# A change to a kernel

A Trainium2 kernel in Tile for eight cores. Each change is traced through the code before it is run; then its result is given, and at the end why.

## The reference

~~~python
import jax
import jax.numpy as jnp
from jax import lax
import numpy as np
D_MODEL = 1024
BATCH = 1
SEQ = 512
DEPTH = 2
CHUNK = 64
N_META = 16
N_HEADS_A = 8
HEAD_DIM = 64
D_A = N_HEADS_A * HEAD_DIM
N_IDX_HEADS = 8
IDX_DIM = HEAD_DIM
TOPK_MAX = 256
POOL_WINDOWS = (2, 4, 8, 16)
N_POOL_GROUPS = len(POOL_WINDOWS)
D_B = D_MODEL // 2
POOL_GROUP_DIM = D_B // N_POOL_GROUPS
Q_BLOCK = 128
ROPE_THETA = 10000.0
EPS = 1e-6
NEG_INF = -1e30
IN_WIDTHS = (D_A, HEAD_DIM, HEAD_DIM, D_A, D_B, D_B, N_IDX_HEADS * IDX_DIM, IDX_DIM, N_IDX_HEADS, 2 * D_MODEL)
D_IN = sum(IN_WIDTHS)
kernel_name = 'hybrid_dsa_pool_gated_block'
def rms_norm(x, g):
    xf = x.astype(jnp.float32)
    y = xf * lax.rsqrt(jnp.mean(xf * xf, axis=-1, keepdims=True) + EPS)
    return (y * g.astype(jnp.float32)).astype(x.dtype)
def rope_tables(length, dim):
    inv_freq = 1.0 / (ROPE_THETA ** (jnp.arange(0, dim, 2, dtype=jnp.float32) / dim))
    ang = jnp.arange(length, dtype=jnp.float32)[:, None] * inv_freq[None, :]
    ang = jnp.concatenate([ang, ang], axis=-1)
    return jnp.cos(ang), jnp.sin(ang)
def apply_rope(x, cos, sin):
    half = x.shape[-1] // 2
    xf = x.astype(jnp.float32)
    rot = jnp.concatenate([-xf[..., half:], xf[..., :half]], axis=-1)
    return (xf * cos + rot * sin).astype(x.dtype)
def chunk_id(pos):
    return jnp.where(pos < N_META, 0, 1 + (pos - N_META) // CHUNK)
def indexer_sparse_attention(q, k, v, q_idx, k_idx, w_idx, k_top):
    B, T = q.shape[0], q.shape[1]
    n_blk = -(-T // Q_BLOCK)
    t_pad = n_blk * Q_BLOCK
    def to_blocks(a):
        a = jnp.pad(a, [(0, 0), (0, t_pad - T)] + [(0, 0)] * (a.ndim - 2))
        return jnp.moveaxis(a.reshape((B, n_blk, Q_BLOCK) + a.shape[2:]), 1, 0)
    key_chunk = chunk_id(jnp.arange(T))
    query_chunk = chunk_id(jnp.arange(t_pad)).reshape(n_blk, Q_BLOCK)
    k_idx_f = k_idx.astype(jnp.float32)
    idx_scale = (N_IDX_HEADS ** -0.5) * (IDX_DIM ** -0.5)
    attn_scale = HEAD_DIM ** -0.5
    gather = jax.vmap(lambda table, ids: table[ids])
    def one_block(args):
        qb, qib, wib, qcb = args
        s = jnp.einsum('bqhd,bkd->bqhk', qib.astype(jnp.float32), k_idx_f)
        score = jnp.einsum('bqhk,bqh->bqk', jax.nn.relu(s), wib.astype(jnp.float32) * idx_scale)
        visible = key_chunk[None, :] <= qcb[:, None]
        score = jnp.where(visible[None], score, NEG_INF)
        _, sel = lax.top_k(score, k_top)
        valid = key_chunk[sel] <= qcb[None, :, None]
        kg = gather(k, sel)
        vg = gather(v, sel)
        logits = jnp.einsum('bqhd,bqkd->bqhk', qb, kg).astype(jnp.float32) * attn_scale
        logits = jnp.where(valid[:, :, None, :], logits, NEG_INF)
        p = jax.nn.softmax(logits, axis=-1).astype(vg.dtype)
        return jnp.einsum('bqhk,bqkd->bqhd', p, vg)
    out = lax.map(one_block, (to_blocks(q), to_blocks(q_idx), to_blocks(w_idx), query_chunk))
    return jnp.moveaxis(out, 0, 1).reshape(B, t_pad, N_HEADS_A, HEAD_DIM)[:, :T]
def multiscale_pool(u, pool_w, pool_b, pool_s):
    B, T, C = u.shape
    G = POOL_GROUP_DIM
    uf = u.astype(jnp.float32)
    cs = jnp.concatenate([jnp.zeros((B, 1, C), jnp.float32), jnp.cumsum(uf, axis=1)], axis=1)
    t1 = jnp.arange(1, T + 1, dtype=jnp.float32)
    means = []
    for g, w in enumerate(POOL_WINDOWS):
        csg = cs[..., g * G:(g + 1) * G]
        lag = jnp.concatenate([jnp.zeros((B, w, G), jnp.float32), csg[:, :T + 1 - w]], axis=1)
        cnt = jnp.minimum(t1, float(w))
        means.append((csg[:, 1:] - lag[:, 1:]) / cnt[None, :, None])
    pooled = (jnp.concatenate(means, axis=-1) - uf).astype(u.dtype).reshape(B, T, N_POOL_GROUPS, G)
    mixed = jnp.einsum('btgc,gcd->btgd', pooled, pool_w) + pool_b.reshape(N_POOL_GROUPS, G)
    return mixed.reshape(B, T, C) * pool_s
def hybrid_layer(x, norm_g, w_in, qn_g, kn_g, pool_w, pool_b, pool_s, w_a, w_b, w_out, cos, sin, k_top):
    B, T, _ = x.shape
    h = rms_norm(x, norm_g)
    proj = jnp.einsum('btd,de->bte', h, w_in)
    q, k, v, gate_a, u_b, gate_b, q_idx, k_idx, w_idx, merge = jnp.split(
        proj, np.cumsum(IN_WIDTHS)[:-1].tolist(), axis=-1)
    cos_h, sin_h = cos[:, None, :], sin[:, None, :]
    q = apply_rope(rms_norm(q.reshape(B, T, N_HEADS_A, HEAD_DIM), qn_g), cos_h, sin_h)
    k = apply_rope(rms_norm(k, kn_g), cos, sin)
    q_idx = apply_rope(q_idx.reshape(B, T, N_IDX_HEADS, IDX_DIM), cos_h, sin_h)
    k_idx = apply_rope(k_idx, cos, sin)
    attn = indexer_sparse_attention(q, k, v, q_idx, k_idx, w_idx, k_top).reshape(B, T, D_A)
    y_a = jnp.einsum('bte,ed->btd', attn * jax.nn.silu(gate_a), w_a)
    pooled = multiscale_pool(u_b, pool_w, pool_b, pool_s)
    y_b = jnp.einsum('bte,ed->btd', pooled * jax.nn.silu(gate_b), w_b)
    g_a, g_b = jnp.split(jax.nn.sigmoid(merge), 2, axis=-1)
    return x + jnp.einsum('btd,de->bte', g_a * y_a + g_b * y_b, w_out)
def setup_float32(seed: int = 0) -> dict:
    key = jax.random.key(0)
    ks = jax.random.split(key, 12)
    def nrm(k, shape, scale):
        return scale * jax.random.normal(k, shape, jnp.float32)
    return {
        'x': nrm(ks[0], (BATCH, SEQ, D_MODEL), 1.0),
        'meta_tokens': nrm(ks[1], (N_META, D_MODEL), 1.0),
        'norm_gain': 1.0 + nrm(ks[2], (DEPTH, D_MODEL), 0.05),
        'w_in': nrm(ks[3], (DEPTH, D_MODEL, D_IN), D_MODEL ** -0.5),
        'q_norm_gain': 1.0 + nrm(ks[4], (DEPTH, HEAD_DIM), 0.05),
        'k_norm_gain': 1.0 + nrm(ks[5], (DEPTH, HEAD_DIM), 0.05),
        'pool_w': nrm(ks[6], (DEPTH, N_POOL_GROUPS, POOL_GROUP_DIM, POOL_GROUP_DIM), POOL_GROUP_DIM ** -0.5),
        'pool_b': nrm(ks[7], (DEPTH, D_B), 0.02),
        'pool_scale': 1.0 + nrm(ks[8], (DEPTH, D_B), 0.1),
        'w_branch_a': nrm(ks[9], (DEPTH, D_A, D_MODEL), D_A ** -0.5),
        'w_branch_b': nrm(ks[10], (DEPTH, D_B, D_MODEL), D_B ** -0.5),
        'w_out': nrm(ks[11], (DEPTH, D_MODEL, D_MODEL), D_MODEL ** -0.5),
    }
def reference_float32(x, meta_tokens, norm_gain, w_in, q_norm_gain, k_norm_gain, pool_w, pool_b, pool_scale,
              w_branch_a, w_branch_b, w_out):
    B, S, _ = x.shape
    k_top = min(TOPK_MAX, S // 4)
    meta = jnp.broadcast_to(meta_tokens.astype(x.dtype)[None], (B, N_META, D_MODEL))
    h = jnp.concatenate([meta, x], axis=1)
    T = S + N_META
    cos, sin = rope_tables(T, HEAD_DIM)
    for l in range(DEPTH):
        h = hybrid_layer(h, norm_gain[l], w_in[l], q_norm_gain[l], k_norm_gain[l], pool_w[l], pool_b[l],
                         pool_scale[l], w_branch_a[l], w_branch_b[l], w_out[l], cos, sin, k_top)
    return h[:, N_META:]
_drawn_inputs = setup_float32
def setup_float32(seed=0):
    import zlib
    import numpy as np
    out = dict(_drawn_inputs(seed))
    spreads = {}
    factors = {'q_norm_gain': 8.0, 'k_norm_gain': 8.0, 'pool_b': 6.016}
    for name, (base, spread) in spreads.items():
        noise = np.random.default_rng([zlib.crc32(name.encode()), seed]).standard_normal(out[name].shape)
        drawn = base * np.exp(spread * noise) if base else spread * noise
        out[name] = jnp.asarray(drawn.astype(out[name].dtype))
    for name, factor in factors.items():
        out[name] = (out[name] * factor).astype(out[name].dtype)
    return out
def setup_inputs():
    return {k: jnp.asarray(v).astype(jnp.bfloat16) for k, v in setup_float32(0).items()}
def reference(**inputs):
    out = reference_float32(**{k: v.astype(jnp.float32) for k, v in inputs.items()})
    return jax.tree.map(lambda v: v.astype(jnp.bfloat16), out)
~~~

## The kernel

This version passes the check below. Parts that the changes do not touch are left out, as marked.

~~~python
import ml_dtypes
import numpy as np
from concourse import mybir
import concourse.bass as bass
from concourse.dve_ops import TENSOR_TENSOR_REDUCE_ADD_MIN
BF = mybir.dt.bfloat16
F16 = mybir.dt.float16
F32 = mybir.dt.float32
F32R = mybir.dt.float32r
A = mybir.AluOpType
AF = mybir.ActivationFunctionType
GROUPS = [list(range(8))]
NT = 80
EPS = 1e-6
NR = 11
def input_shard_spec():
# ... lines 17 to 23 stand in the diff
        cos, sin = np.cos(ang).astype(np.float32).T, np.sin(ang).astype(np.float32).T
        tab[c, :, 0:80] = np.concatenate([cos, cos, cos, cos], 0)
        tab[c, :, 80:160] = np.concatenate([sin, sin, sin, sin], 0)
        for half in range(2):
            own = (64 * np.arange(8)[:, None] + 32 * half + np.arange(32)[None, :]).reshape(-1)
# ... lines 29 to 36 stand in the diff
    pair = (q[:, None] == q[None, :]).astype(np.float32)
    rot = np.zeros((128, 128), np.float32)
    for b in (0, 64):
        for d in range(32):
            rot[b + d + 32, b + d] = -1.0
            rot[b + d, b + d + 32] = 1.0
    rotd = np.zeros((128, 128), np.float32)
    rotd[0:64, 0:64] = rotd[0:64, 64:128] = rot[0:64, 0:64]
    sel_a, sel_b = pair.copy(), pair.copy()
    sel_a[64:], sel_b[:64] = 0.0, 0.0
    swd = np.zeros((128, 128), np.float32)
    swd[0:64] = sel_a[0:64][np.arange(64) ^ 32]
    return np.concatenate([ident, sel_a, rot, rotd, swd, sel_b], 1).astype(ml_dtypes.bfloat16)
def _pool_table():
    inv = np.zeros((4, 16), np.float32)
    for g, w in enumerate((2, 4, 8, 16)):
        inv[g] = w / np.minimum(np.arange(1, 17), w)
    return np.broadcast_to(inv.reshape(1, 64), (128, 64)).astype(np.float32)
def kernel(tc, ins, outs):
# ... lines 56 to 60 left out
    pid_sp = nc.sync.partition_id()
    pid_g = nc.gpsimd.partition_id()
    with (
        tc.sbuf_pool(name="const", bufs=1) as cst,
# ... lines 65 to 68 left out
        tc.psum_pool(name="lg", bufs=2) as plg,
        tc.manual_schedule(),
    ):
        V, S, P, T = nc.vector, nc.scalar, nc.gpsimd, nc.tensor
        w_in = ins["w_in"]
        def pj(shape, dt=F32):
            return ppj.tile(shape, dt, name="pj", tag="pj")
        def lg(shape):
            return plg.tile(shape, F32, name="lg", tag="lg")
        xr = cst.tile([NT, 1024], BF, name="xr")
        nc.sync.dma_start(out=xr[0:64, :], in_=ins["x"][0])
        gb = cst.tile([128, 768], BF, name="gb")
        S.dma_start(out=gb[:], in_=gtab[:, :])
        nc.sync.dma_start(out=xr[64:80, :], in_=ins["meta_tokens"][:, :])
        sv0 = cst.tile([16, 128], BF, name="sv0")
        S.dma_start(out=sv0[:], in_=ins["norm_gain"].rearrange("l (k p) -> (l k) p", p=128))
        sg4 = cst.tile([4, 64], BF, name="sg4")
        def wsrc(l, a, b):
            return w_in[l].rearrange("(k p) n -> p k n", p=128)[:, :, a if b is None else slice(a, b)]
        W = [dict(), dict()]
        def load_w(l, key, gated=True):
            d = W[l]
            def dma(o, i):
                if gated:
                    P.memset(o[0:1, 0, 0:1], 0.0)
                nc.sync.dma_start(out=o, in_=i)
            if key == "I":
                t = wp.tile([128, 8, 584], BF, name="WI")
                dma(t[:, 0:4, :], wsrc(l, 2176, 2760)[:, 0:4, :])
                dma(t[:, 4:8, :], wsrc(l, 2176, 2760)[:, 4:8, :])
            elif key == "Q":
                t = wp.tile([128, 8, 640], BF, name="WQ")
                dma(t[:, :, 512:640], wsrc(l, 512, 640))
                dma(t[:, :, 0:512], wsrc(l, 0, 512))
            elif key == "U":
                t = wp.tile([128, 8, 512], BF, name="WU")
                dma(t[:], wsrc(l, 1152, 1664))
            elif key == "G":
                t = wp.tile([128, 8, 384], BF, name="WG")
                dma(t[:, :, 0:128], wsrc(l, bass.ds(pid_sp * 128 + (pid_sp >> 2) * 512 + 640, 128), None))
                dma(t[:, :, 128:384], wsrc(l, bass.ds(pid_sp * 256 + 2760, 256), None))
            elif key == "A":
                t = wp.tile([128, 4, 1024], BF, name="WA")
                dma(t[:], ins["w_branch_a"][l].rearrange("(k p) n -> p k n", p=128))
            elif key == "B":
                t = wp.tile([128, 4, 1024], BF, name="WB")
                dma(t[:], ins["w_branch_b"][l].rearrange("(k p) n -> p k n", p=128))
            elif key == "O":
                t = wp.tile([128, 8, 1024], BF, name="WO")
                for hf in range(2):
                    s = slice(512 * hf, 512 * hf + 512)
# ... lines 120 to 134 stand in the diff
        invt = cst.tile([128, 64], F32, name="invt")
        onesr = cst.tile([128, 128], F32R, name="onesr")
        V.memset(onesr[:].bitcast(F32), 1.0 / 1024.0)
        blkr = cst.tile([128, 128], F32R, name="blkr")
        V.memset(blkr[:].bitcast(F32), 0.0)
        V.memset(blkr[0:64, 0:64].bitcast(F32), 1.0 / 64.0)
        V.memset(blkr[64:128, 64:128].bitcast(F32), 1.0 / 64.0)
        ones1 = cst.tile([128, 1], F32, name="ones1")
        V.memset(ones1[:], 1.0)
        neg = cst.tile([128, 1], F32, name="neg")
        V.memset(neg[:], -1.0)
        mm = cst.tile([128, 16 * NR - 126], F32, name="mm")
        V.memset(mm[:], -1e29)
        epsc = cst.tile([128, 2], F32, name="epsc")
        V.memset(epsc[:, 0:1], EPS)
        V.memset(epsc[:, 1:2], float(np.log(0.125)))
        zer = cst.tile([128, 512], BF, name="zer")
        V.memset(zer[:], 0.0)
        def pe_busy(n):
            t = lg([128, 512])
# ... lines 155 to 161 left out
        QI = cst.tile([128, 4, 2, 64], F16, name="QI")
        U = cst.tile([128, 4, 112], F32, name="U")
        P.memset(U[:], 0.0)
        send = wk.tile([128, 128], F32, name="send")
        P.memset(send[64:128, 64:96], 0.0)
        idb, sel = gb[:, 0:128], (gb[:, 128:256], gb[:, 640:768])
        gf = cst.tile([128, 640], F32, name="gf")
# ... lines 169 to 171 left out
        cosT, sinT, vmask = ct[:, 0:80], ct[:, 80:160], ct[:, 160:424]
        id16 = cst.tile([128, 128], F16, name="id16")
        vec = cst.tile([128, 40], F32, name="vec")
        ps = pj([128, 16], BF)
# ... lines 176 to 178 left out
        for hf in range(2):
            ps = pj([128, 4, NT], BF)
# ... lines 181 to 185 left out
        g4 = cst.tile([64, 4], F32, name="g4")
        def small_vectors(step):
            if step == 1:
# ... lines 189 to 193 left out
            ps = pj([64, 4], BF)
            T.transpose(ps[:], sg4[:], idb[0:4, 0:4])
            V.tensor_copy(g4[:], ps[:])
        css = []
        def scaled_tables(l):
            cs = cst.tile([128, 4, NT], F32, name=f"cs{l}")
            for i in (1, 0):
                for j, tab in enumerate((cosT, sinT)):
                    col = 32 + 4 * i + 2 * j + l
                    P.tensor_scalar(out=cs[:, 2 * i + j, :], in0=tab, scalar1=vec[:, col : col + 1], scalar2=None, op0=A.mult)
            css.append(cs)
        def bc(ap, n):
# ... lines 206 to 219 stand in the diff
            s = halves[hf]
            S.activation(out=sq[:, s, :], in_=src, func=AF.Square)
            V.tensor_tensor(out=xg[:, s, :], in0=src, in1=vec[:, 8 * l + 4 * hf : 8 * l + 4 * hf + 4].unsqueeze(2).broadcast_to([128, 4, NT]), op=A.mult)
        def norm_tiles():
            sq = wk.tile([128, 8, NT], F32R, name="sq", tag="LS")
            xg = wk.tile([128, 8, NT], F32, name="xg", tag="t25b")
            return sq, xg
        sq, xg = norm_tiles()
        for hf in range(2):
            norm_half(hf, xp[hf][:], 0, sq, xg)
        for l in range(2):
            last = l == 1
            Wl = W[l]
            nt = 64 if last else NT
# ... lines 234 to 239 left out
            S.activation(out=rstd[:], in_=rstd[:], func=AF.Exp, scale=-0.5)
            if l == 0:
                V.tensor_copy(gf[:], gb[:, 0:640])
                V.tensor_copy(id16[:], idb)
                V.tensor_copy(ind[:], idb[0:4, 0:4].unsqueeze(2).broadcast_to([4, 4, NT]))
# ... lines 245 to 247 left out
            for s in halves:
                V.tensor_tensor(out=h32[:, s, :], in0=xg[:, s, :], in1=bc(rstd[:], 4), op=A.mult)
                S.copy(out=hi[:, s, :], in_=h32[:, s, :])
            for s in halves:
                V.tensor_tensor(out=lo[:, s, :], in0=h32[:, s, :], in1=hi[:, s, :], op=A.subtract)
            if l == 0:
                for hf in range(2):
                    S.copy(out=xT[:, halves[hf], :], in_=xp[hf][:])
            hio = wk.tile([128, 8, 64], F16, name="hio")
            P.tensor_copy(hio[:], hi[:, :, 0:64])
# ... lines 258 to 278 left out
            if last:
                ofull = wk.tile([128, 2, 8, 256], BF, name="ofull")
                shared += [ofull[:, 0, :, 0:128], ofull[:, 0, :, 128:256], ofull[:, 1]]
            with tc.collective(replica_groups=GROUPS, shared_outs=shared, sems=len(shared)) as cc:
# ... lines 283 to 285 left out
                S.copy(out=raw[:], in_=ps0[:])
# ... lines 287 to 292 left out
                V.tensor_tensor(out=kr[:, 0, :], in0=psk[:, 0, :], in1=cosT, op=A.mult)
                V.tensor_tensor(out=kr[:, 1, :], in0=psk[:, 1, :], in1=sinT, op=A.mult)
                ks = wk.tile([128, NT], F32, name="ks")
                V.tensor_tensor(out=ks[:], in0=kr[:, 0, :], in1=kr[:, 1, :], op=A.add)
                kir = wk.tile([128, 2, 64], F16, name="kir")
                P.tensor_copy(kir[:, 0, :], ks[:, 0:64])
                P.tensor_tensor(out=kir[:, 1, :], in0=ks[:, 0:64], in1=kir[:, 0, :], op=A.subtract)
                cc.remote_dma_broadcast_einops(KIr, kir[:].rearrange("p j f -> p (j f)"), remote_sem=cc.sems[0], repeat="R p f -> S p R f")
                cc.wait_inc(cc.sems[0], 16, acquire=[KIr])
                cc.remote_dma_broadcast_einops(hall[:].rearrange("p r k f -> p r (k f)"), hio[:].rearrange("p k f -> p (k f)"), remote_sem=cc.sems[1], repeat="R p f -> S p R f")
                cc.wait_inc(cc.sems[1], 16, acquire=[hall[:]])
                P.tensor_copy(KIm[:, 0, :], ks[:, 64:80])
                P.tensor_tensor(out=KIm[:, 1, :], in0=ks[:, 64:80], in1=KIm[:, 0, :], op=A.subtract)
# ... lines 306 to 317 stand in the diff
                        if i is None:
                            nc.sync.dma_start(out=pw[:], in_=ins["pool_w"].rearrange("l g c d -> c (l g) d"))
                        else:
                            nc.sync.dma_start(out=o, in_=i)
                else:
                    load_w(1, "U")
                    load_w(1, "G")
                WU, WG = Wl["U"], Wl["G"]
                qir = wk.tile([128, 4, 64], F32, name="qir")
                qt = wk.tile([128, 2, 4, 64], F32, name="qt")
                def q_half(g):
                    s = slice(2 * g, 2 * g + 2)
                    S.copy(out=qir[:, s, :], in_=psq[g][:, 0])
                    V.tensor_tensor(out=qt[:, 0, s, :], in0=qir[:, s, :], in1=bc(cosT[:, 0:64], 2), op=A.mult)
                def q_rot(g):
                    s = slice(2 * g, 2 * g + 2)
                    T.matmul(psq[g][:, 1].rearrange("p a b -> p (a b)"), lhsT=rot, rhs=qir[:, s, :].rearrange("p a b -> p (a b)"), start=True, stop=True, skip_group_check=True)
                    V.tensor_tensor(out=qt[:, 1, s, :], in0=psq[g][:, 1], in1=bc(sinT[:, 0:64], 2), op=A.mult)
                    V.tensor_tensor(out=qir[:, s, :], in0=qt[:, 0, s, :], in1=qt[:, 1, s, :], op=A.add)
                    S.copy(out=QI[:, s, 0, :], in_=qir[:, s, :])
                    S.copy(out=QI[0:64, s, 1, :], in_=QI[64:128, s, 0, :])
# ... lines 339 to 358 left out
                S.copy(out=wrow[:], in_=psw[:])
                if last:
# ... lines 361 to 370 left out
                S.copy(out=wcol[:], in_=psw[:])
                if last:
                    xrows(1)
                acc_s = {0: vmask}
                def score_mm(h):
                    sp = lg([128, 264]) if h % 3 < 2 else pj([128, 264])
# ... lines 377 to 386 left out
                    if c in acc_s:
                        V.scalar_tensor_tensor(out=Sc[:], in0=R[:], scalar=w, in1=acc_s[c], op0=A.mult, op1=A.add)
                    else:
                        V.tensor_scalar(out=Sc[:], in0=R[:], scalar1=w, scalar2=None, op0=A.mult)
# ... lines 391 to 394 left out
                for h in range(8):
                    score_mm(h)
                    if last and h in (1, 2):
                        S.copy(out=xs[hp[h - 1], :], in_=xrow[h - 1][:].rearrange("p a b -> p (a b)"))
# ... lines 399 to 405 left out
                    elif h == 6:
                        S.copy(out=rawk[:], in_=ps0[:])
                        psv = pj([64, NT])
                        proj(psv[:], cols(WQ, 576, 64), parts=rest)
                Sc = wk.tile([128, 264], F32, name="Sc")
                V.tensor_tensor(out=Sc[:], in0=acc_s[0], in1=acc_s[1], op=A.add)
# ... lines 412 to 416 left out
                S.copy(out=qraw[:], in_=psq2[:, :, 0:nt])
# ... lines 418 to 427 left out
                S.copy(out=send16[0:64, 128:192], in_=psv[:, 0:64])
                S.copy(out=vT[:], in_=psv[:, 64:80])
# ... lines 430 to 432 left out
                psb = pj([128, NT])
                T.matmul(psb[:], lhsT=blkr[:], rhs=ksq[:], start=True, stop=True)
                krs = wk.tile([128, NT], F32, name="krs")
                S.activation(out=krs[:], in_=psb[:], func=AF.Ln, bias=epsc[:, 0:1])
                S.activation(out=krs[:], in_=krs[:], func=AF.Exp, scale=-0.5)
                for p in range(2, 4):
                    proj(psu[:, p, :], cols(WU, 128 * p, 128), parts=rest)
                S.copy(out=send16[:, 192:256].rearrange("p (g t) -> p g t", g=4), in_=psu[:, :, 48:64])
                S.copy(out=RV16[:, 0, 192:256].rearrange("p (g t) -> p g t", g=4), in_=psu[:, :, 64:80])
                S.copy(out=U[:, :, 48:112], in_=psu[:, :, 0:64])
                S.copy(out=U[:, :, 16:32], in_=psu[:, :, 64:80])
                UW = wk.tile([128, 4, NT], F32, name="UW")
                for g in range(4):
                    S.activation(out=UW[:, g, :], in_=psu[:, g, :], func=AF.Copy, scale=float(2 << g))
# ... lines 447 to 449 left out
                def gate_tile(t):
                    ps = pj([128, 512])
                    gate_mm(ps, t, 0)
                    gate_mm(ps, t, 1)
                    return ps
                def sigmoid_steps(out, src, tmp):
                    return (
                        lambda: S.activation(out=tmp, in_=src, func=AF.Exp, scale=-1.0),
                        lambda: S.activation(out=tmp, in_=tmp, func=AF.Ln, bias=1.0),
                        lambda: S.activation(out=out, in_=tmp, func=AF.Exp, scale=-1.0),
                    )
                def sigmoid(out, src, tmp):
                    S.activation(out=tmp, in_=src, func=AF.Exp, scale=-1.0)
                    S.activation(out=tmp, in_=tmp, func=AF.Ln, bias=1.0)
                    S.activation(out=out, in_=tmp, func=AF.Exp, scale=-1.0)
                psx = pj([128, 512])
                psn, gmm = psx[:, 0 : 4 * nt].rearrange("p (a b) -> p a b", a=4), psx[:, 320:368].rearrange("p (a b) -> p a b", a=3)
                T.matmul(psn, lhsT=blkr[:], rhs=qsq[:], start=True, stop=True, skip_group_check=True)
                if not last:
                    for t in range(3):
                        for k in range(8):
                            T.matmul(gmm[:, t, :], lhsT=WG[:, k, 128 * t : 128 * t + 128], rhs=hi[:, k, 64:80], start=k == 0, stop=k == 7, skip_group_check=True)
                rq = wk.tile([128, 4, nt], F32, name="rq")
# ... lines 473 to 482 stand in the diff
                    1: lambda: V.tensor_tensor(out=q1[:, 0], in0=qraw[:], in1=bc(cs[:, 0, 0:nt], 4), op=A.mult),
                    2: lambda: V.tensor_tensor(out=k2[:, 0:2, :], in0=psk[:], in1=cs[:, 2:4, :], op=A.mult),
                    3: lambda: V.tensor_tensor(out=q1[:, 1], in0=psr[:], in1=bc(cs[:, 1, 0:nt], 4), op=A.mult),
                }
                LN = 8 * NR
                LO = 128 - LN
                sw = wk.tile([128, 264], F32, name="sw")
                m8 = wk.tile([128, LN], F32, name="m8")
# ... lines 491 to 499 left out
                P.tensor_tensor(out=k2[:, 2, :], in0=k2[:, 0, :], in1=k2[:, 1, :], op=A.add)
                P.tensor_tensor(out=k2[:, 3, :], in0=k2[:, 2, :], in1=krs[:], op=A.mult)
                P.tensor_copy(send16[:, 0:64], k2[:, 3, 0:64])
                P.tensor_tensor(out=send16[:, 64:128], in0=k2[:, 3, 0:64], in1=send16[:, 0:64], op=A.subtract)
                cc.remote_dma_broadcast_einops(RV[:, 1:9, :], send[:], remote_sem=cc.sems[2], repeat="R p f -> S p R f")
                cc.wait_inc(cc.sems[2], 16, acquire=[RV[:, 1:9, :]])
                load_w(l, "B")
                load_w(l, "A")
                qs = wk.tile([128, 4, nt], F32, name="qs")
                QH = wk.tile([128, 4, 2, 64], F16, name="QH")
                QHm = wk.tile([128, 4, 2, 16], F16, name="QHm")
# ... lines 511 to 516 stand in the diff
                    copy(out=X[:, :, 0, :], in_=qs[:, :, c])
                    copy(out=X[0:64, :, 1, :], in_=X[64:128, :, 0, :])
                def split_lo(X, c):
                    P.tensor_tensor(out=X[64:128, :, 1, :], in0=qs[64:128, :, c], in1=X[64:128, :, 0, :], op=A.subtract)
                    P.tensor_tensor(out=X[64:128, :, 0, :], in0=qs[0:64, :, c], in1=X[0:64, :, 0, :], op=A.subtract)
                split_hi(QH, slice(0, 64))
                split_lo(QH, slice(0, 64))
                AA = wk.tile([128, 13, 112], F32, name="AA")
                a1, a2, a3, a4 = AA[:, 0:4], AA[:, 4:7], AA[:, 8:10], AA[:, 12:13]
                asel = AA[:, 0:13:4]
                def pool_sums(part):
                    if part == 0:
                        P.tensor_copy(U[:, :, 32:48], RV16[:, bass.ds(pid_g, 1), 192:256].rearrange("p o (g t) -> p (o g) t", g=4))
                        P.tensor_tensor(out=a1[:, :, 1:112], in0=U[:, :, 1:112], in1=U[:, :, 0:111], op=A.add)
                        return
                    P.tensor_tensor(out=a2[:, :, 3:112], in0=a1[:, 1:4, 3:112], in1=a1[:, 1:4, 1:110], op=A.add)
                    P.tensor_tensor(out=a3[:, :, 7:112], in0=a2[:, 1:3, 7:112], in1=a2[:, 1:3, 3:108], op=A.add)
                    P.tensor_tensor(out=a4[:, :, 15:112], in0=a3[:, 1:2, 15:112], in1=a3[:, 1:2, 7:104], op=A.add)
                pooled = wk.tile([128, 4, nt], F16, name="pooled")
                def pool_diff():
                    P.tensor_tensor(out=pooled[:, :, 0:64], in0=asel[:, :, 48:112], in1=UW[:, :, 0:64], op=A.subtract)
                    if not last:
                        pmm = wk.tile([128, 4, 16], F32, name="pmm")
                        P.tensor_tensor(out=pmm[:], in0=asel[:, :, 16:32], in1=invc, op=A.mult)
                        P.tensor_tensor(out=pooled[:, :, 64:80], in0=pmm[:], in1=UW[:, :, 64:80], op=A.subtract)
                sga, sgb = rcv[:, 0:4, 0, :], rcv[:, 4:8, 0, :]
                def exchange_gates():
                    cc.remote_dma_broadcast_einops(rcv[:].rearrange("p r t f -> p r (t f)"), snd[:].rearrange("p r t f -> p r (t f)"), remote_sem=cc.sems[3], rearrange="R P S F -> S P R F")
                    cc.wait_inc(cc.sems[3], 16, acquire=[rcv[:]])
                    load_w(l, "O")
                    if l == 0:
                        for key in "IQ":
                            load_w(1, key)
                Vt = wk.tile([128, 5, 2, 64], F16, name="Vt")
                def v_tiles():
                    psv = pj([128, 5, 64])
                    for t in range(4):
                        for j in range(4):
                            T.matmul(psv[32 * j : 32 * j + 32, t, :], lhsT=RV16[0:64, 1 + 4 * (t % 2) + j, 128 + 32 * (t // 2) : 160 + 32 * (t // 2)], rhs=id16[0:64, 0:64], start=True, stop=True, tile_position=(0, 32 * j), skip_group_check=True)
# ... lines 556 to 563 stand in the diff
                    Ls[p] = L[:, 240:768]
                    for o, n, src in (
                        (240, 256, lambda j: RV16[:, 1:9, 64 * j : 64 * j + 32]),
                        (496, 16, lambda j: khm[:, j, :]),
                        (512, 256, lambda j: RV16[:, 1:9, 64 * j + 32 : 64 * j + 64]),
# ... lines 569 to 588 stand in the diff
                def finish_gates():
                    pool_sums(0)
                    P.tensor_tensor(out=snd[:, :, 0, 0:64], in0=th0[:], in1=graw[:], op=A.mult)
                    if not last:
                        P.tensor_copy(snd[:, :, 1:3, 64:80], thm[:, 0, 1:3, :].unsqueeze(1).broadcast_to([128, 8, 2, 16]))
                        P.tensor_tensor(out=snd[:, :, 0, 64:80], in0=thm[:, 0, 0:1, :].broadcast_to([128, 8, 16]), in1=thm[:, 1, 0:1, :].broadcast_to([128, 8, 16]), op=A.mult)
                        split_hi(QHm, slice(64, 80), P.tensor_copy)
                        split_lo(QHm, slice(64, 80))
                    exchange_gates()
# ... lines 598 to 612 stand in the diff
                if last:
                    sg2[2]()
                    finish_gates()
                m8x = wk.tile([128, LN], F32, name="m8x")
                for hf in range(2):
                    V.tensor_copy(m8x[hp[hf], :], m8[hp[1 - hf], :])
                thr = wk.tile([128, 4], F32, name="thr")
                V.tensor_tensor(out=mm[:, 0 : LN - LO + 1], in0=m8[:, LO - 1 : LN], in1=m8x[:, LO - 1 : LN][:, ::-1], op=A.min)
                V.tensor_tensor(out=thr[:, 1:2], in0=m8[:, LN - 1 : LN], in1=m8x[:, LO - 1 : LO], op=A.is_gt)
                V.reduce_max(out=thr[:, 0:1], in_=mm[:], axis=mybir.AxisListType.X)
                if last:
                    po = pj([128, 3, 2, 64])
                    msc = po2 = pj([128, 512])
                    pf = po2[0:1, 128:129]
                else:
# ... lines 628 to 633 stand in the diff
                    for hf in range(2):
                        V.tensor_scalar(out=M[hp[hf], 264 * hf : 264 * hf + 264], in0=Sc[hp[hf], :], scalar1=thr[hp[hf], 0:1], scalar2=-1e30, op0=A.is_lt, op1=A.mult)
                    if flag:
                        V.tensor_copy(fl[:], pf)
                    V.tensor_copy(M[hp[1], 0:264], M[hp[0], 0:264])
                    V.tensor_copy(M[hp[0], 264:528], M[hp[1], 264:528])
                sts, Ps, dgs, PTs = {}, {}, {}, {}
                def ttr_op(p, Lm):
                    V.custom_op(TENSOR_TENSOR_REDUCE_ADD_MIN, out=Lm[:], in0=Ls[p], in1=M[:], s0=3e38, s1=neg[:], accum_out=sts[p][:, 0:1])
                def ttr(p):
# ... lines 644 to 646 left out
                    Ps[p] = wk.tile([128, 528], F16, name=f"P{p}")
                    return lambda: S.activation(out=Ps[p][:], in_=Lm[:], func=AF.Exp, scale=-1.0, bias=st[:, 0:1], accum_out=st[:, 1:2]), Lm
# ... lines 649 to 669 left out
                if not last:
                    po = pj([128, 3, 2, 64])
                    po2 = pj([128, 512])
                if last:
                    psp = po2[:, 256:512].rearrange("p (a b) -> p a b", a=4)
                pom = po2[:, 128:256].rearrange("p (a b c) -> p a b c", a=4, b=2)
                def fill(n):
                    for _ in range(n):
                        T.matmul(po[:].rearrange("p a b c -> p (a b c)"), lhsT=zer[:, 0:128], rhs=zer[:, 0:384], start=True, stop=True, skip_group_check=True)
                if last:
                    fill(3)
                def normalize(out, tot):
                    V.reciprocal(out=tot, in_=tot)
                    V.tensor_scalar(out=out[:], in0=id16[:], scalar1=tot, scalar2=None, op0=A.mult)
                def diag(p):
                    dgs[p] = wk.tile([128, 128], F16, name=f"dg{p}")
                    normalize(dgs[p], sts[p][:, 1:2])
# ... lines 687 to 695 stand in the diff
                    PTs[p] = wk.tile([128, 4, 2, 64], F16, name=f"PT{p}")
                def sm_meta(g):
                    o = po2[0:16, 256:512]
                    for p in (2 * g, 2 * g + 1):
# ... lines 700 to 706 stand in the diff
                        eng(out=PT[:, 0:256], in_=pt[:, 0:256])
                        half(out=PT[:, 256:512], in_=pt[:, 256:512])
                def sm_pv(p):
                    o = po[:, p].rearrange("p a b -> p (a b)") if p < 3 else po2[:, 0:128]
                    for t in range(5):
                        r = slice(0, 16 if t == 4 else 128)
                        x = PTm[:, p] if t == 4 else PTs[p][:, t]
                        T.matmul(o, lhsT=Vt[r, t].rearrange("k a b -> k (a b)"), rhs=x.rearrange("k b c -> k (b c)"), start=t == 0, stop=t == 4, skip_group_check=True)
                vcopy = lambda out, in_: V.tensor_copy(out, in_)
                scopy = lambda out, in_: S.copy(out=out, in_=in_)
# ... lines 717 to 727 left out
                def branch_gate(key, ps, dst, hf):
                    o = (0 if key == "A" else 4) + 2 * hf
                    V.tensor_tensor(out=dst[:, halves[hf], :].rearrange("p (r j) f -> p r j f", j=2), in0=ps[:].rearrange("p (r j) f -> p r j f", j=2), in1=rcv[:, o : o + 2, 1:3, :], op=A.mult)
                def branch(key, src, dst, hf):
                    branch_gate(key, branch_mm(key, src, hf), dst, hf)
                def pool_mix():
                    T.matmul(psp if last else psp[:], lhsT=pbs[:, l, :], rhs=ind[:, :, 0:nt], start=True, stop=False, skip_group_check=True)
                    for g in range(4):
                        T.matmul(psp[:, g, :], lhsT=pws[:, 4 * l + g, :], rhs=pooled[:, g, :], start=False, stop=True, skip_group_check=True)
                za = wk.tile([128, 4, nt], F16, name="za")
                def gate_za(part):
                    for h in range(2):
                        r = hp[h]
                        if part == 0:
                            V.tensor_tensor(out=za[r, 0:3, 0:64], in0=po[r, :, h, :], in1=sga[r, 0:3, 0:64], op=A.mult)
                        elif part == 1:
                            V.tensor_tensor(out=za[r, 3, 0:64], in0=po2[r, 64 * h : 64 * h + 64], in1=sga[r, 3, 0:64], op=A.mult)
                        else:
                            V.tensor_tensor(out=za[r, :, 64:80], in0=pom[r, :, h, :], in1=sga[r, :, 64:80], op=A.mult)
                e0()
                if not last:
                    sg2[2]()
# ... lines 750 to 755 stand in the diff
                e2()
                if last:
                    pool_mix()
                diag(0)
                e3, _ = ttr(3)
                if last:
                    V.tensor_tensor(out=zb[:], in0=psp, in1=sgb, op=A.mult)
                if not last:
                    for p in range(4):
                        for j in range(2):
# ... lines 766 to 786 stand in the diff
                    psp = pj([128, 4, nt])
                    pool_mix()
                    mst = wk.tile([128, 3], F32, name="mst")
                    V.reduce_max(out=mst[:, 0:1], in_=pm_, axis=mybir.AxisListType.X)
                    V.tensor_scalar(out=mst[:, 1:2], in0=mst[:, 0:1], scalar1=-1.0, scalar2=None, op0=A.mult)
                    V.tensor_tensor(out=zb[:], in0=psp[:], in1=sgb, op=A.mult)
                    Pm = wk.tile([128, 16], F16, name="Pm")
                    S.activation(out=Pm[:], in_=pm_, func=AF.Exp, bias=mst[:, 1:2], accum_out=mst[:, 2:3])
                    dm = wk.tile([128, 128], F16, name="dm")
                    normalize(dm, mst[:, 2:3])
                sm_pv(2)
                sm_pv(3)
                gate_za(0)
                gate_za(1)
                if last:
                    bps.append(branch_mm("B", zb, 1))
                else:
# ... lines 804 to 809 stand in the diff
                    bps.append(branch_mm("B", zb, 1))
                for hf in range(2):
                    branch_gate("B", bps[hf], zb2, hf)
                for hf in range(2):
                    branch("A", za, za2, hf)
                    V.tensor_tensor(out=z[:, halves[hf], :], in0=za2[:, halves[hf], :], in1=zb2[:, halves[hf], :], op=A.add)
                if not last:
                    xn = wk2.tile([128, 8, NT], F32, name="xT")
                    sq, xg = norm_tiles()
                    for hf in range(2):
# ... lines 820 to 824 left out
                        V.scalar_tensor_tensor(out=xn[:, halves[hf], :], in0=ps[:], scalar=1.0, in1=xT[:, halves[hf], :], op0=A.mult, op1=A.add)
                        norm_half(hf, xn[:, halves[hf], :], 1, sq, xg)
                    xT = xn
                else:
                    ob = wk.tile([128, 2, 256], BF, name="ob")
                    dst = outs[0][0].rearrange("(r p) (h f) -> h p r f", p=64, h=2)
                    for i, (c0, n) in enumerate(((0, 128), (128, 128), (256, 256))):
# ... lines 832 to 837 left out
                        V.scalar_tensor_tensor(out=o, in0=acc[:, 0:n], scalar=1.0, in1=xs[:, c0 : c0 + n], op0=A.mult, op1=A.add)
# ... lines 839 to 844 left out
~~~

## The check

Each version is built for the chip and then run in the instruction-level simulator with its race detector on. The run must end, and the outputs must be finite and agree with the reference within bounds. A version can fail by a data race, a semaphore race, a deadlock, NaN or inf, wrong values, a read of memory that it has not written, or a refusal by the build. The simulator fills memory that was never written with NaN and refuses most reads of bytes that still belong to an earlier tile. Tile gives a tile its slot at its first write; tiles of one tag take their slots in the order in which the code first writes them, while other ready work may be reordered; a deadlock over slots is found when the kernel is built.

## Change 1, to the kernel above

~~~diff
--- before.py
+++ after.py
@@ -17,7 +17,7 @@
     return {"x": (None, ("core_a", "core_b", "hbm"), None)}
 def _core_tables():
     inv = (1.0 / (np.float32(10000.0) ** (np.arange(0, 64, 2, dtype=np.float32) / np.float32(64)))).astype(np.float32)
-    tab = np.zeros((8, 128, 160 + 264), np.float32)
+    tab = np.zeros((8, 128, 160 + 264 + 1), np.float32)
     for c in range(8):
         pos = np.concatenate([16 + 64 * c + np.arange(64), np.arange(16)]).astype(np.float32)
         ang = (pos[:, None] * inv[None, :]).astype(np.float32)
@@ -29,8 +29,9 @@
             order = (1, -1)[half]
             idx = np.concatenate([16 + own, 8 * half + np.arange(8)][::order])
             vis = np.concatenate([own // 64 <= c, np.ones(8, bool)][::order])
-            tab[c, 64 * half : 64 * half + 64, 160:] = np.where(vis, -(idx * 1e-30), -1e30)[None, :]
-    return tab.reshape(8 * 128, 424)
+            tab[c, 64 * half : 64 * half + 64, 160:424] = np.where(vis, -(idx * 1e-30), -1e30)[None, :]
+        tab[c, :, 424] = c >= 4
+    return tab.reshape(8 * 128, 425)
 def _common_tables():
     ident = np.eye(128, dtype=np.float32)
     q = np.arange(128) % 64
@@ -120,15 +121,15 @@
                     dma(t[:, :, s], ins["w_out"][l].rearrange("(k p) n -> p k n", p=128)[:, :, s])
             d[key] = t
         load_w(0, "I", False)
-        ct = cst.tile([128, 424], F32, name="ct")
+        ct = cst.tile([128, 425], F32, name="ct")
         nc.sync.dma_start(out=ct[:], in_=ctab[bass.ds(pid_sp * 128, 128), :])
         load_w(0, "Q", False)
         P.dma_start(out=sg4[0:2, :], in_=ins["q_norm_gain"][:, :])
         P.dma_start(out=sg4[2:4, :], in_=ins["k_norm_gain"][:, :])
         pw = cst.tile([128, 8, 128], BF, name="pw")
-        psb_ = cst.tile([128, 8, 128], BF, name="psb")
+        ps2 = cst.tile([128, 2], BF, name="ps2")
+        psc = cst.tile([128, 2], F32, name="psc")
         pb4 = cst.tile([4, 2, 128], BF, name="pb4")
-        ps4 = cst.tile([4, 2, 128], BF, name="ps4")
         pws = cst.tile([128, 8, 128], F16, name="pws")
         pbs = cst.tile([4, 2, 128], F16, name="pbs")
         ind = cst.tile([4, 4, NT], F16, name="ind")
@@ -206,14 +207,7 @@
             return ap.unsqueeze(1).broadcast_to([ap.shape[0], n, ap.shape[1]])
         def scale_pool(l):
             for g in range(4):
-                a = psb_[:, 4 * l + g]
-                if l == 0:
-                    S.activation(out=a, in_=a, func=AF.Copy, scale=0.5 / (1 << g))
-                else:
-                    P.tensor_scalar(out=a, in0=a, scalar1=0.5 / (1 << g), scalar2=None, op0=A.mult)
-        def scale_pool_w(l):
-            s = slice(4 * l, 4 * l + 4)
-            P.tensor_tensor(out=pws[:, s], in0=pw[:, s], in1=psb_[:, s], op=A.mult)
+                S.activation(out=pws[:, 4 * l + g], in_=pw[:, 4 * l + g], func=AF.Copy, scale=0.5 / (1 << g))
         halves = [slice(0, 4), slice(4, 8)]
         hp = [slice(0, 64), slice(64, 128)]
         def norm_half(hf, src, l, sq, xg):
@@ -306,12 +300,10 @@
                 if l == 0:
                     load_w(0, "U")
                     load_w(0, "G")
-                    row = lambda nm: ins[nm].rearrange("l c -> (l c)").unsqueeze(0)
                     for o, i in (
+                        (ps2[:], ins["pool_scale"][:, bass.ds((pid_sp & 3) * 128, 128)].rearrange("l c -> c l")),
                         (invt[:], itab[:, :]),
                         (pb4[:], ins["pool_b"].rearrange("l (g d) -> g l d", g=4)),
-                        (ps4[:], ins["pool_scale"].rearrange("l (g d) -> g l d", g=4)),
-                        (psb_[:].rearrange("p a b -> p (a b)"), row("pool_scale").broadcast_to([128, 1024])),
                         (pw[:].rearrange("p a b -> p (a b)"), None),
                     ):
                         P.memset(o[(slice(0, 1),) + (0,) * (len(o.shape) - 2) + (slice(0, 1),)], 0.0)
@@ -473,10 +465,12 @@
                 S.activation(out=rq[:], in_=psn, func=AF.Ln, bias=epsc[:, 0:1])
                 S.activation(out=rq[:], in_=rq[:], func=AF.Exp, scale=-0.5, bias=epsc[:, 1:2])
                 if not last:
+                    P.tensor_scalar(out=psc[:], in0=ps2[:], scalar1=-1.0, scalar2=ct[:, 424:425], op0=A.add, op1=A.mult)
+                    P.tensor_scalar(out=psc[:], in0=psc[:], scalar1=1.0, scalar2=None, op0=A.add)
                     thm = wk.tile([128, 2, 3, 16], F32, name="thm")
-                    S.copy(out=thm[:, 1, 0, :], in_=gmm[:, 0, :])
                     sigmoid(thm[:, 0], gmm, thm[:, 0])
                     scale_pool(0)
+                    S.activation(out=thm[:, 1, 0, :], in_=gmm[:, 0, :], func=AF.Copy, scale=psc[:, l : l + 1])
                 gate0 = gate_tile(0)
                 q1 = wk.tile([128, 2, 4, nt], F32, name="q1")
                 hooks = {
@@ -511,6 +505,8 @@
                 khm = wk.tile([128, 2, 16], F16, name="khm")
                 P.tensor_copy(khm[:, 0, :], k2[:, 3, 64:80])
                 P.tensor_tensor(out=khm[:, 1, :], in0=k2[:, 3, 64:80], in1=khm[:, 0, :], op=A.subtract)
+                if not last:
+                    P.tensor_copy(pbs[:], pb4[:])
                 P.tensor_tensor(out=qs[:], in0=q1[:, 0], in1=q1[:, 1], op=A.add)
                 P.tensor_tensor(out=qs[:], in0=qs[:], in1=rq[:], op=A.mult)
                 def split_hi(X, c, copy=S.copy):
@@ -556,8 +552,8 @@
                     T.matmul(psv[0:16, 4, :], lhsT=vT[0:64, :], rhs=id16[0:64, 0:64], start=True, stop=True, skip_group_check=True)
                     return psv
                 def v_evac(psv):
-                    S.copy(out=Vt[:, 0:4], in_=psv[:, 0:4, :].unsqueeze(2).broadcast_to([128, 4, 2, 64]))
-                    S.copy(out=Vt[0:16, 4], in_=psv[0:16, 4, :].unsqueeze(1).broadcast_to([16, 2, 64]))
+                    V.tensor_copy(out=Vt[:, 0:4], in_=psv[:, 0:4, :].unsqueeze(2).broadcast_to([128, 4, 2, 64]))
+                    V.tensor_copy(out=Vt[0:16, 4], in_=psv[0:16, 4, :].unsqueeze(1).broadcast_to([16, 2, 64]))
                 Ls = {}
                 def logits(p):
                     L = lg([128, 1024])
@@ -569,20 +565,18 @@
                     ):
                         for j in range(2):
                             T.matmul(L[:, o : o + n], lhsT=QH[:, p], rhs=src(j), start=j == 0, stop=j == 1, skip_group_check=True)
+                gate1 = gate_tile(1)
                 if not last:
                     psv = v_tiles()
-                gate1, gate2 = gate_tile(1), gate_tile(2)
+                gate2 = gate_tile(2)
                 if last:
                     psv = v_tiles()
                 logits(0)
-                logits(1)
                 graw = wk.tile([128, 8, 64], F32, name="graw")
                 th0 = wk.tile([128, 8, 64], F32, name="th0")
                 th1 = wk.tile([128, 8, 64], F32, name="th1")
-                S.copy(out=graw[:].rearrange("p a b -> p (a b)"), in_=gate0[:])
-                if not last:
-                    v_evac(psv)
-                for step in sigmoid_steps(th0[:], graw[:], th0[:]):
+                S.activation(out=graw[:].rearrange("p a b -> p (a b)"), in_=gate0[:], func=AF.Copy, scale=psc[:, l : l + 1])
+                for step in sigmoid_steps(th0[:], gate0[:].rearrange("p (r f) -> p r f", r=8), th0[:]):
                     step()
                 def merge_steps(t, ps):
                     return sigmoid_steps(snd[:, :, t, 0:64], ps[:].rearrange("p (r f) -> p r f", r=8), th1[:])
@@ -598,15 +592,9 @@
                     pool_sums(1)
                     pool_diff()
                     if not last:
-                        scale_pool_w(0)
-                        P.tensor_tensor(out=pbs[:], in0=pb4[:], in1=ps4[:], op=A.mult)
                         scaled_tables(1)
-                        scale_pool(1)
-                        scale_pool_w(1)
                 for step in merge_steps(1, gate1):
                     step()
-                if last:
-                    v_evac(psv)
                 sg2 = merge_steps(2, gate2)
                 sg2[0]()
                 sg2[1]()
@@ -628,6 +616,7 @@
                     msc = pj([128, 512])
                     pf, pm_, pst = msc[0:1, 0:1], msc[:, 16:32], msc[0:16, 128:256]
                 T.matmul(pf, lhsT=thr[:, 1:2], rhs=ones1[:], start=True, stop=True, skip_group_check=True)
+                logits(1)
                 M = wk.tile([128, 528], BF, name="M")
                 fl = wk.tile([1, 1], mybir.dt.int32, name="fl")
                 def mask(flag=False):
@@ -687,9 +676,7 @@
                 PTm = wk.tile([16, 4, 2, 64], F16, name="PTm")
                 pts = {}
                 def sm_tr(p):
-                    if p % 2 == 0:
-                        pts[p // 2] = lg([128, 2, 512])
-                    pt = pts[p // 2][:, p % 2]
+                    pts[p] = pt = lg([128, 512])
                     for hf in range(2):
                         for i in range(2):
                             T.matmul(pt[:, 256 * hf + 128 * i : 256 * hf + 128 * i + 128], lhsT=Ps[p][:, 272 * hf + 128 * i : 272 * hf + 128 * i + 128], rhs=dgs[p][:], start=True, stop=True, skip_group_check=True)
@@ -700,7 +687,7 @@
                         T.matmul(o[:, 128 * (p % 2) : 128 * (p % 2) + 128], lhsT=Ps[p][:, 256:272], rhs=dgs[p][:], start=True, stop=True, skip_group_check=True)
                     S.copy(out=PTm[:, 2 * g : 2 * g + 2].rearrange("p a b c -> p (a b c)"), in_=o)
                 def sm_evac(p, eng, half=None):
-                    pt, PT = pts[p // 2][:, p % 2], PTs[p][:].rearrange("p a b c -> p (a b c)")
+                    pt, PT = pts[p], PTs[p][:].rearrange("p a b c -> p (a b c)")
                     if half is None:
                         eng(out=PT, in_=pt)
                     else:
@@ -750,6 +737,7 @@
                     finish_gates()
                 logits(2)
                 e1, _ = ttr(1)
+                v_evac(psv)
                 e1()
                 logits(3)
                 e2, _ = ttr(2)
@@ -766,21 +754,22 @@
                             T.matmul(msc[32 * p : 32 * p + 32, 16:32], lhsT=QHm[:, p], rhs=khm[:, j, :], start=j == 0, stop=j == 1, tile_position=(0, 32 * p), skip_group_check=True)
                 e3()
                 fill(1 if last else 3)
+                sm_tr(0)
                 diag(1)
-                sm_tr(0)
+                sm_evac(0, vcopy)
                 sm_tr(1)
                 sm_meta(0)
                 diag(2)
+                sm_evac(1, scopy)
                 diag(3)
-                sm_evac(0, vcopy)
-                sm_evac(1, scopy)
                 sm_tr(2)
+                sm_evac(2, vcopy)
                 sm_tr(3)
+                sm_meta(1)
+                sm_evac(3, scopy)
                 sm_pv(0)
                 sm_pv(1)
-                sm_evac(2, vcopy)
-                sm_evac(3, scopy)
-                sm_meta(1)
+                fill(1)
                 if last:
                     bps = [branch_mm("B", zb, 0)]
                 else:
@@ -804,6 +793,7 @@
                     T.matmul(pst, lhsT=Pm[:], rhs=dm[:], start=True, stop=True, skip_group_check=True)
                     PmT = wk.tile([16, 4, 2, 16], F16, name="PmT")
                     S.copy(out=PmT[:].rearrange("p a b c -> p (a b c)"), in_=pst)
+                    scale_pool(1)
                     bps = [branch_mm("B", zb, 0)]
                     T.matmul(pom, lhsT=Vt[0:16, 4].rearrange("k a b -> k (a b)"), rhs=PmT[:], start=True, stop=True, skip_group_check=True)
                     gate_za(2)
~~~

### Trace

1. Hunks, in order.
   - `tab` goes from 424 to 425 columns; column 424 holds `c >= 4`, and the mask write is limited to `160:424`.
   - `ct` is `[128, 425]`. `psb_` and `ps4` go; `ps2` (BF `[128,2]`) and `psc` (F32 `[128,2]`) arrive.
   - `scale_pool` writes `pws` from `pw` on ScalarE; `scale_pool_w` goes.
   - The load list gains a strided `pool_scale` load into `ps2` and loses two loads.
   - `psc` is built on GpSimd; `thm[:, 1, 0, :]` is scaled by `psc`.
   - `pbs` becomes a copy of `pb4`.
   - `v_evac` moves to VectorE.
   - `gate1` comes before `v_tiles()`, `logits(1)` moves away, `graw` is scaled, and `th0` reads `gate0`.
   - `finish_gates` loses pool scaling; the old `v_evac` calls go.
   - `logits(1)` now follows the `pf` matmul.
   - `sm_tr` takes one `lg` tile `[128,512]` per `p`; `sm_evac` follows.
   - `v_evac(psv)` follows `ttr(1)`.
   - The softmax tail is reordered, and `fill(1)` is added after `sm_pv(1)`.
   - `scale_pool(1)` is added after the `PmT` copy.

2. Table. The return reshapes to `8*128, 425`; `ct` reads rows `pid_sp*128` on. The declaration of `ctab` is left out. `cosT`, `sinT` and `vmask` still end at column 424, so the extra column reaches only `psc`.

3. Does moving the pool scale keep the algebra? The reference has `(pooled @ w + b) * s * silu(gate_b)`. Now `pws` is `pw * 0.5/(1<<g)`, `pbs` is `pb4`, and `s` multiplies the raw gate. Gate columns start at `pid*128 + (pid>>2)*512 + 640`: core 0 at 640, core 3 at 1024 (gate_a), core 4 at 1664, core 7 at 2048 (gate_b, 1664 to 2176). Cores 4 to 7 load `pool_scale` columns `(pid&3)*128`, 0 to 384, which match. `psc = (ps2-1)*flag + 1` is 1 on cores 0 to 3 and `s` on 4 to 7. The sigmoid reads unscaled `gate0` and `gmm`. The algebra holds.

4. Who writes the new names? `ps2` is written by its sync DMA in layer 0, gated by a memset of `[0:1, 0:1]`; both columns and all partitions arrive before the GpSimd read. The destination is 256 elements of 2 bytes with a source step of 512 in the last dim; the Trainium skill's DMA page says a non-contiguous last dim lowers to one descriptor per element, which is slow and still correct. Whether the builder objects to such a load is not stated. `psc` is made once at layer 0 from SBUF operands only, which GpSimd may touch, and `psc[:, l : l + 1]` serves both layers. The second GpSimd instruction reads the same partitions that the same core wrote.

5. `pws` for layer 0 is written by `scale_pool(0)` before `pool_mix()`, and for layer 1 by `scale_pool(1)` in layer 0's tail. `pw` is loaded in layer 0. `pbs[:]` covers both layers. All reads have writers.

6. Is `V.tensor_copy(out=..., in_=...)` a legal spelling? `split_hi(QHm, slice(64, 80), P.tensor_copy)` calls `copy(out=..., in_=...)` on the same method name, so yes. VectorE reads `psv` in PSUM as its only tensor input and writes F16 SBUF, which is legal.

7. `pj` slots. The pool's depth is left out. In layer 0 `psv` is held until `v_evac` after `ttr(1)`. New tiles whose first writes come before that are `gate2` and `msc`; `gate0` is released by ScalarE work ahead of them. `po` is first written by `fill(3)` after `e3()`, and `po2` by `sm_meta(0)`, both behind `v_evac` in the code. In layer 1 `po2` and `po` are first written before `v_evac`, but `gate0` and `gate1` are freed by earlier ScalarE steps. No printed cycle appears.

8. `lg` slots, two of two banks each. `L0` and `L1` occupy both; `logits(2)` needs `L0` read by `ttr(0)`, and `logits(3)` needs `ttr(1)`, which is written earlier. Then `pt0` follows `ttr(2)`, `pt1` follows `ttr(3)`, `pt2` follows `sm_evac(0, vcopy)`, and `pt3` follows `sm_evac(1, scopy)`. Each release precedes the taker in code, so no cycle.

9. Softmax operands. `sm_tr(0)` uses `dgs[0]` from `diag(0)`, ahead of it. `sm_tr(1)` and `sm_meta(0)` use `dgs[1]` after `diag(1)`. `diag(2)` and `diag(3)` precede `sm_tr(2)`, `sm_tr(3)` and `sm_meta(1)`. Both halves of `PTm` exist before `sm_pv(0)`. That order is sound.

10. What does the new `fill(1)` touch? The body is `T.matmul(po[:].rearrange("p a b c -> p (a b c)"), lhsT=zer[:, 0:128], rhs=zer[:, 0:384], start=True, stop=True, ...)`. It covers all 128 partitions and columns 0 to 383 of `po`, which is all of `po`. `zer` is memset to 0.0, so the product is zero. With `start=True` the write overwrites: the Trainium skill's PSUM page says a first matmul clears the bits and overwrites the data at its outputs.

11. What is live in `po` then? `sm_pv(0)` writes `po[:, 0]` (columns 0 to 127) and `sm_pv(1)` writes `po[:, 1]` (128 to 255). Both come immediately before `fill(1)`. Does anything read them between? The first reader is `gate_za(0)`, `in0=po[r, :, h, :]`, placed after `sm_pv(2)` and `sm_pv(3)`. Only `sm_pv(2)` rewrites its part, `po[:, 2]`; `sm_pv(3)` goes to `po2[:, 0:128]`. So columns 0 to 255 are zero when read.

12. Can ordering rescue it? The TensorE page states that matmuls start and complete in program order, and the overlapping writes to `po` are a tracked dependency, so the zeros land after the two products. The older `fill(1 if last else 3)` and `fill(3)` stand before any `sm_pv`, where nothing in `po` is live. No race arises, and zero is finite.

13. Size of the effect. `za[:, 0:3]` is zero for `p` 0 and 1, which is four of eight heads, on all 64 tokens of every core, in both layers; the meta columns come from `pom` and survive. The gains of 8 on q and k make the softmax sharp, so the missing head outputs are of the order of v. Half of the input of `w_a` disappears, a loss of order a tenth or more of the output's spread, far above bf16 rounding.

14. Weighing. The overwrite is certain on every schedule. The strided `ps2` load is the only remaining doubt about the build, and the `pj` depth the only one about slots; neither shows a fault in print. The forecast is a run that ends with finite, wrong outputs because `fill(1)` erases `sm_pv(0)` and `sm_pv(1)`.

Verdict before the run: it gives wrong values (chance of passing: 3 in 100).

### Result

The version gave wrong values.

~~~text
AssertionError: relative error 3.375506e-01 > 2e-2
assert 0.33755064366697274 < 0.02
~~~

## Trying a fix

Steps 10 to 12 already found this fault: the added `fill(1)` zeroes the finished products of `sm_pv(0)` and `sm_pv(1)`. The relative error 3.375506e-01, against the limit 2e-2, fits four of eight heads missing, as step 13 estimated.

~~~diff
--- before.py
+++ after.py
@@ -768,7 +768,7 @@
                 sm_meta(1)
                 sm_evac(3, scopy)
+                fill(1)
                 sm_pv(0)
                 sm_pv(1)
-                fill(1)
                 if last:
                     bps = [branch_mm("B", zb, 0)]
~~~

With `fill(1)` ahead of `sm_pv(0)`, the zeros reach `po` before any product in it, and each `sm_pv` starts its own group with `start=True`. No later filler writes `po` before `gate_za(0)`. No tile or slot is added. The remaining risk is a second numeric fault hidden by the 0.34 error, perhaps in the moved pool scale, but its algebra holds in steps 3 and 5. Chance of passing: 93 in 100.

The patched version passed the check.

The pass confirms that the position of `fill(1)` was the fault and that the rest of change 1 agrees with the reference; the patched version was not run on a chip. The patch cures the fault: the filler now writes `po` while it holds no live product. It adds no wait and keeps the filler, giving up only its place behind `sm_pv(1)`. No other printed `fill` call needs mending.

## Why change 1 failed

The deciding rule comes from the code together with the Trainium skill's PSUM page: a matmul with `start=True` overwrites the data at its outputs, whether or not its operands are zero. Before the change every printed `fill` call stood ahead of the first `sm_pv` of its layer, so it met no live product in `po`. The TensorE page says matmuls complete in program order, so a chip would also lose these heads; not run.

The trace in hindsight. The forecast was right, and steps 10 to 12 decided it. One statement is false. Step 7 says of `gate2` and `msc` that `gate0` "is released by ScalarE work ahead of them". That holds for `msc`, but `gate2 = gate_tile(2)` stands before the printed reads of `gate0` (`graw` and the first step into `th0`), so in layer 0 `gate2` takes a slot beside `gate0`, `gate1` and `psv` or waits for those reads. The slip did not touch the verdict. The pass of the patched version settles the doubts of steps 4 and 7: the build accepts the strided `ps2` load, and the `pj` slots suffice. Steps 2 and 7 rested on left-out lines, the declaration of `ctab` and the pool's depth.

To carry over. When a dummy matmul with `start=True` is added to keep TensorE busy, check that its whole output range holds no product that is still to be read at that place in program order, and that no accumulation group is still open elsewhere in the same bank on the 32-partition quadrants it writes, since it clears the written-bits there.
